# A change to a kernel

A Trainium2 kernel in raw Bass. Each change is traced through the code before it is run; then its result is given, and at the end why.

## The inputs

From the reference program:

~~~python
D_MODEL = 2048
BATCH = 1
SEQ = 256
DEPTH = 1
D_HGRN = D_MODEL // 2
HGRN_HEAD_DIM = 128
HGRN_HEADS = D_HGRN // HGRN_HEAD_DIM
D_CONV = D_MODEL - D_HGRN
D_MIX = D_HGRN + D_CONV
CONV_WIDTH = 3
CHUNK = 64
D_FF = -(-8 * D_MODEL // (3 * 256)) * 256
EPS = 1e-6
SPLIT_SIZES = (D_HGRN, D_HGRN, D_HGRN, D_HGRN, D_HGRN, D_CONV, D_CONV, D_CONV)
D_IN_PROJ = sum(SPLIT_SIZES)
SPLIT_OFFSETS = [int(o) for o in np.cumsum(SPLIT_SIZES)[:-1]]
N_HEADS_MLA = 8
Q_LORA_RANK = 512
KV_LORA_RANK = 512
QK_NOPE_DIM = 128
QK_ROPE_DIM = 64
QK_HEAD_DIM = QK_NOPE_DIM + QK_ROPE_DIM
V_HEAD_DIM = 128
MLA_WIDTH = N_HEADS_MLA * V_HEAD_DIM
N_HEADS_SB = 8
SB_HEAD_DIM = 128
SB_WIDTH = N_HEADS_SB * SB_HEAD_DIM
D_FF_2 = -(-8 * D_MODEL // (3 * 256)) * 256
D_IN = Q_LORA_RANK + KV_LORA_RANK + QK_ROPE_DIM + 3 * SB_WIDTH + 2 * D_MODEL
Q_BLOCK = 128
ROPE_THETA = 10000.0
_drawn_inputs = setup_inputs
def setup_inputs(seed=0):
    out = dict(first_inputs(seed))
    for name, value in second_inputs(seed + 1).items():
        if name != "x":
            out[name + "_2"] = value
    return out
def setup_inputs(seed=0):
    import zlib
    import numpy as np
    out = dict(_drawn_inputs(seed))
    spreads = {}
    factors = {'hgrn_norm_w': 6.934,
     'ffn_norm_w': 4.356,
     'final_norm_w': 2.677,
     'g_norm1_2': 7.138,
     'g_norm2_2': 4.209,
     'g_q_latent_2': 8.0,
     'g_kv_latent_2': 8.0,
     'g_q_head_2': 8.0,
     'g_k_head_2': 8.0}
    for name, (base, spread) in spreads.items():
        noise = np.random.default_rng([zlib.crc32(name.encode()), seed]).standard_normal(out[name].shape)
        drawn = base * np.exp(spread * noise) if base else spread * noise
        out[name] = __import__('jax').numpy.asarray(drawn.astype(out[name].dtype))
    for name, factor in factors.items():
        out[name] = (out[name] * factor).astype(out[name].dtype)
    return out
~~~

## The kernel

This version passes the check below. Parts that the changes do not touch are left out, as marked.

~~~python
from contextlib import ExitStack
import numpy as np
import concourse.bass as bass
from concourse import mybir
F32 = mybir.dt.float32
F32R = mybir.dt.float32r
U8 = mybir.dt.uint8
ALU = mybir.AluOpType
ACT = mybir.ActivationFunctionType
AX_X = mybir.AxisListType.X
ds = bass.ds
P = 128
S = 256
TT = S // P
D = 2048
KT = D // P
NB = 512
CK = 2
RING = 4
ADA_RING = 2
EPS = 1e-6
# ... lines 22 to 26 left out
GROUPS = HEADS // GH_HEADS
GW = GH_HEADS * P
LEVELS = 7
NOPE, ROPE, VD = 128, 64, 128
QH = NOPE + ROPE
LAT = 512
C_PE, C_SB, C_GA = 2 * LAT, 2 * LAT + ROPE, 2 * LAT + ROPE + 3 * DH
C_KV = HEADS * QH
TRI = 3 * P
ADA = 6 * D // NB
# ... lines 37 to 44 left out
    before = (r < t).astype(np.float32)
# ... lines 46 to 53 left out
    half = ROPE // 2
# ... lines 55 to 58 left out
def later(i):
    return not isinstance(i, int) or i > 0
class Count:
    def __init__(self, eng, sem):
        self.eng, self.sem, self.n, self.shift = eng, sem, 0, 0
    def done(self, ins):
        ins.then_inc(self.sem, 1)
        self.n += 1
        self.eng.wait_ge(self.sem, self.n + self.shift)
    def enter(self, i, first, per):
        self.shift, self.start, self.per = (i - first) * per, self.n, per
    def leave(self, rounds):
        assert self.n - self.start == self.per, (self.n - self.start, self.per)
        self.n, self.shift = self.start + self.per * rounds, 0
def build_program(nc, a, out):
    V, A, T = nc.vector, nc.scalar, nc.tensor
    with ExitStack() as ctx:
        def sb(name, shape, dt=F32, stack=ctx):
            return stack.enter_context(nc.sbuf_tensor(name, shape, dt))
        def sem(name):
            return ctx.enter_context(nc.semaphore(name))
        ada = sb("ada", [P, ADA * 4])
        raw = sb("raw", [P, RING, CK, NB])
        hi = sb("hi", [P, RING, CK, NB], F32R)
        lo = sb("lo", [P, RING, CK, NB], F32R)
        op_hi = sb("op_hi", [P, KT, S], F32R)
        op_lo = sb("op_lo", [P, KT, S], F32R)
# ... lines 86 to 101 left out
        small = sb("small", [P, 6, 32])
        mod = sb("mod", [P, KT])
        ident = plain[:, 0:P]
        after = plain[:, P:2 * P]
# ... lines 106 to 112 stand in the diff
            op2_hi = sb("op2_hi", [P, 4, S], F32R, stack=use)
            op2_gap = sb("op2_gap", [P, 7 * 8 * P], stack=use)
# ... lines 115 to 125 left out
            xw2 = sb("xw2", [P, TT, D], stack=use)
# ... lines 127 to 137 left out
            xn = sb("xn", [P, TT, D], stack=use)
            stage = sb("stage", [P, 2, CK, S], stack=use)
# ... lines 140 to 143 left out
            gt_row = sb("gt_row", [P, D], stack=use)
# ... lines 145 to 162 left out
                gt_tmp = sb("gt_tmp", [P, TT, NB], stack=inner)
            f_g = sb("f_g", [P, TT, NB], stack=use)
            f_a = sb("f_a", [P, TT, NB], stack=use)
            f_hi = sb("f_hi", [P, 2, CK, S], F32R, stack=use)
            f_lo = sb("f_lo", [P, 2, CK, S], F32R, stack=use)
# ... lines 168 to 198 left out
        with ExitStack() as use:
            acc = use.enter_context(nc.psum_tensor("acc", [P, 2, TT, NB], F32))
            tp = use.enter_context(nc.psum_tensor("tp", [P, 2, NB], F32))
            aux = use.enter_context(nc.psum_tensor("aux", [P, 2, NB], F32))
# ... lines 203 to 210 left out
        hi_ready, lo_ready = sem("hi_ready"), sem("lo_ready")
        chunk_used = sem("chunk_used")
# ... lines 213 to 217 left out
        sq_done, var_ready, root_ready, norm_ready = sem("squares_done"), sem("variance_ready"), sem("root_ready"), sem("norm_ready")
        tp_ready, stage_ready, op_ready = sem("transposed"), sem("stage_ready"), sem("operand_ready")
        s_out = sem("out_stored")
# ... lines 221 to 228 stand in the diff
        w_ada = chunks(a["w_ada_2"][0])
        CH, BL = {}, {}
# ... lines 231 to 237 left out
        OG = {}
# ... lines 239 to 242 left out
        def sp_chunk(sp, c, i, per, src, n=NB):
            if c >= RING or later(i):
                sp.wait_ge(lo_ready, i * per + c - RING + 1)
            sp.dma_start(raw[:, c % RING, :, 0:n], src).then_inc(raw_ready[c % RING], 16)
        def act_chunk(act, c, i, per, n=NB):
            k = c % RING
            act.wait_ge(raw_ready[k], i * (per // RING * 16) + 16 * (c // RING) + 16)
            if c >= RING or later(i):
                act.wait_ge(chunk_used, i * per + c - RING + 1)
            A.activation(hi[:, k, :, 0:n], raw[:, k, :, 0:n], ACT.Copy).then_inc(hi_ready, 1)
        def dve_chunk(dve, c, i, per, n=NB):
            k = c % RING
            dve.wait_ge(hi_ready, i * per + c + 1)
            V.tensor_tensor(lo[:, k, :, 0:n], raw[:, k, :, 0:n], hi[:, k, :, 0:n].bitcast(F32),
                            ALU.subtract).then_inc(lo_ready, 1)
        def pe_chunk(pe, c, i, per, into, kt, first, last, n=NB, left=(op_hi, op_lo), half=None, late=None):
            k = c % RING
            pe.wait_ge(lo_ready, i * per + c + 1)
            for t in range(TT):
                for kk in range(CK):
                    if late is not None and t == 0 and kk == 1:
                        pe.wait_ge(op_ready, late)
                    lh, ll = (o[:, kt + kk, t * P:(t + 1) * P] for o in left)
                    dst = into[:, t, 0:n]
                    T.matmul(dst, lh, hi[:, k, kk, 0:n], start=first and kk == 0, stop=False)
                    T.matmul(dst, lh, lo[:, k, kk, 0:n], start=False, stop=False)
                    mm = T.matmul(dst, ll, hi[:, k, kk, 0:n], start=False, stop=last and kk == CK - 1)
# ... lines 270 to 275 stand in the diff
        def turns(eng, n, body):
            body(0)
# ... lines 278 to 285 left out
        def sp_pairs(sp, name, n, src, also=None):
            def pair(i):
                for m in range(2):
                    for k in range(8):
                        sp_chunk(sp, CH[name] + 8 * m + k, i, 16, src(i, m, k))
# ... lines 291 to 297 stand in the diff
                if k == 0:
# ... lines 299 to 306 stand in the diff
            def pair(i):
# ... lines 308 to 322 left out
        def block_done(eng, name, i, m, parts=8):
            eng.wait_ge(chunk_used, i * (2 * parts) + CH[name] + parts * (m + 1))
        def norm_squares_only(act, n, t, src=None, into=None):
# ... lines 326 to 338 left out
        def norm_begin(dve, cd, n):
            dve.wait_ge(sq_done, TT * (n + 1))
            ss, v, r = (small[:, j, 0:TT] for j in (0, 1, 2))
            cd.done(V.tensor_scalar(v, ss, 1.0 / D, EPS, ALU.mult, ALU.add))
            V.reciprocal(r, v).then_inc(var_ready, 1)
        def norm_end(dve, cd, n):
            v, y, tmp = (small[:, j, 0:TT] for j in (1, 3, 4))
            dve.wait_ge(root_ready, n + 1)
            cd.done(V.tensor_tensor(tmp, y, y, ALU.mult))
# ... lines 348 to 383 stand in the diff
                G = g0 + g
                if G >= 2:
                    pe.wait_ge(stage_ready, CK * (G - 1))
# ... lines 387 to 392 left out
        def act_operand(act, g0, n, scale, bias=None, only=None):
            for g in range(n) if only is None else only:
# ... lines 395 to 398 left out
                for kk in range(CK):
                    m = CK * g + kk
                    A.activation(stage[:, G % 2, kk], tp[:, G % 2, kk * S:(kk + 1) * S], ACT.Identity,
                                 scale=scale(m) if scale else 1.0, bias=bias(m) if bias else 0.0).then_inc(stage_ready, 1)
        def dve_operand_by_tile(dve, cd, G, kt):
            for kk in range(CK):
                dve.wait_ge(stage_ready, CK * G + kk + 1)
# ... lines 406 to 411 stand in the diff
                dve.wait_ge(stage_ready, CK * (G + 1))
                cd.done(V.tensor_copy(op_hi[:, kt:kt + CK], stage[:, G % 2]))
                V.tensor_tensor(op_lo[:, kt:kt + CK], stage[:, G % 2], op_hi[:, kt:kt + CK].bitcast(F32),
                                ALU.subtract).then_inc(op_ready, 1)
        def pe_fed(pe, op, n, src):
            pe_operand(pe, OG[op], n, src, only=range(min(2, n)))
            def feed(k):
                if 0 < k and k + 1 < n:
                    pe_operand(pe, OG[op], n, src, only=[k + 1])
                if k < n:
                    pe.wait_ge(op_ready, OG[op] + k + 1)
            return feed
        s_table = sem("tables_loaded")
        def pe_busy(pe, n, width):
            for _ in range(n):
# ... lines 427 to 437 stand in the diff
                        dst = tp[:, G % 2, kk * S + t * P:kk * S + (t + 1) * P]
                        ins = T.transpose(dst, xn[:, t, c:c + P], ident)
# ... lines 440 to 452 stand in the diff
            return lambda k: act_operand(act, OG[op], n, scale, bias, only=[k]) if k < n else None
# ... lines 454 to 513 left out
        def dve_ada_at(dve, cd, n, ring, before=True):
# ... lines 515 to 520 left out
        def pe_ada_at(pe, n, before=True):
# ... lines 522 to 528 left out
        REC = (((4 * DH, ACT.Silu), (DH + NB, ACT.Copy), (2 * DH + NB, ACT.Copy)),
# ... lines 530 to 761 left out
            A.activation(small[:, 3, 0:4], small[:, 2, 0:4], ACT.Sqrt).then_inc(h_sem["root"], 1)
# ... lines 763 to 871 left out
            dve.wait_ge(h_sem["root"], g + 1)
# ... lines 873 to 1054 left out
        LEFT = (((op2_hi, op2_lo), 0), ((op2_hi, op2_lo), 2)) + tuple(((op_hi, op_lo), kt) for kt in (0, 2, 4, 6, 12, 14))
# ... lines 1056 to 1199 left out
        AHEAD = 3
        def act_ahead(act, name, ks):
            for k in ks:
                act_chunk(act, CH[name] + k, 0, 16)
        def dve_ahead(dve, name, ks):
            for k in ks:
                dve_chunk(dve, CH[name] + k, 0, 16)
        def act_gu(act, n, feed, roots=None):
            name, f = f"gu{n}", ff[n]
            p0 = BL[name] % 2
            def pair(i):
                for c, (m, k) in enumerate(pair_order(i)):
                    if m == 0 and not later(i):
                        feed(k)
                    if n == 1 or later(i) or c >= AHEAD:
                        act_chunk(act, CH[name] + c, i, 16)
                    if roots and not later(i):
                        if c in (8, 9):
                            norm_squares_only(act, roots, c - 8)
                        if c == 10:
                            norm_root(act, roots)
                    if c == (9 if later(i) else 13):
                        act.wait_ge(chunk_used, CH[name] + i * 16 + (8 if later(i) else 8 + TOGETHER))
                        if later(i):
                            act.wait_ge(f["ev"], i * 16)
                        elif roots:
                            act.wait_ge(norm_ready, TT * (roots + 1))
                        if roots:
                            for t in range(TT):
                                ins = A.activation(f_g[:, t], acc[:, p0, t], ACT.Silu, scale=small[:, 3, t:t + 1])
                        else:
                            ins = A.activation(f_g[:], acc[:, p0], ACT.Silu)
                        ins.then_inc(f["g"], 1)
                        act.wait_ge(f["g"], i + 1)
                        act.sem_inc(acc_free[p0])
                    if 0 <= c - 3 < TURN and later(i):
                        act_turn(act, n, i - 1, c - 3)
            turns(act, 11, pair)
# ... lines 1238 to 1255 left out
        def dve_gu(dve, cd, n, feed, roots=None, begun=None):
# ... lines 1257 to 1259 left out
            def pair(i, with_ada):
                if with_ada and not isinstance(i, int):
                    cd.enter(i, 1, 9)
                for c, (m, k) in enumerate(pair_order(i)):
# ... lines 1264 to 1279 left out
                    if with_ada:
                        ada_at(i, c)
# ... lines 1282 to 1288 stand in the diff
            gu_turns(dve, n, pair)
        def pe_gu(pe, n, feed):
            name = f"gu{n}"
            def at(with_ada):
                def f(i, k):
# ... lines 1294 to 1296 left out
                        pe_ada(pe, ADA - 1, 0)
                    elif n == 2 and isinstance(i, int) and k == 5:
# ... lines 1299 to 1311 stand in the diff
        def pe_row(pe, n, base):
            pe.wait_ge(ada_kept, base // 4 + 4)
            T.transpose(aux[0:KT, 0, 0:P], ada[:, base:base + KT], ident).then_inc(row_turned, 1)
# ... lines 1315 to 1317 left out
        def pool_row_out(pool, n):
            pool.wait_ge(row_kept, n + 1)
            pool.dma_start(gate_rows[n].rearrange("(k p) -> k p", p=P), gt_row[0:KT, 0:P]).then_inc(row_out, 16)
        def pool_row_in(pool, n):
            pool.wait_ge(row_out, 16 * n + 16)
# ... lines 1323 to 1332 stand in the diff
        def act_dn(act, n):
            f, c0 = ff[n], CH[f"dn{n}"]
            for j in range(STEPS):
                q, kc = dn_at(j)
                if j >= 2:
                    act.wait_ge(chunk_used, c0 + 2 * j - 2)
# ... lines 1339 to 1365 stand in the diff
                        dve_turn(dve, n, 10)
                    if j == 22:
                        readout(0, m)
                if n == 1 and j == 1:
                    dve_ada_keep(dve, A_DN1 - 1, 0)
                s = j - 2
                if n == 1 and s >= 0:
                    if s < DN1_ADA:
                        dve_ada(dve, cd, A_DN1 + s // 8, 0, s % 8, ada_ring2)
                    if s >= 8 and s % 8 == 1:
                        dve_ada_keep(dve, A_DN1 + s // 8 - 1, 0)
                if n == 1 and j == 23:
                    dve_eps_row(cd)
                if n == 1 and j == 24:
                    dve_modulation(dve, cd, 16, C_GN1, 8)
                if n == 1 and j in (32, 36):
                    t = (j - 32) // 4
                    dve.wait_ge(s_row, 16)
                    dve.wait_ge(x_added, 2)
                    dve.wait_ge(chunk_used, c0 + 2 * (30, 34)[t])
                    V.tensor_tensor(xw2[:, t, 0:HALF], x[:, t, 0:HALF], wrow[:, 0:HALF], ALU.mult).then_inc(xw_ready, 1)
# ... lines 1387 to 1392 stand in the diff
            cd.done(V.scalar_tensor_tensor(out=mod[:], in0=ada[:, base:base + KT], scalar=1.0, in1=cols[:, gain:gain + KT], op0=ALU.add, op1=ALU.mult))
        def pe_dn(pe, n, lo_done):
            f, c0, b = ff[n], CH[f"dn{n}"], BL[f"dn{n}"]
# ... lines 1396 to 1412 stand in the diff
        def readout_dn1(dve):
            def f(q, m):
# ... lines 1415 to 1423 left out
                for t in range(TT):
# ... lines 1425 to 1430 left out
                    V.tensor_tensor(xw2[:, t, c], x[:, t, c], wrow[:, c], ALU.mult).then_inc(xw_ready, 1)
                dve.sem_inc(acc_free[p])
            return f
        def act_norm_first(act):
            c2, c3 = slice(2 * NB, 3 * NB), slice(3 * NB, D)
# ... lines 1436 to 1475 stand in the diff
        def all_tiles(ring, c):
            return ring[:, c % RING].rearrange("p a (b n) -> p (a b) n", n=ROPE)
        C2 = CH["in2"]
        G_UP, G_SB, G_GATE, G_PP, G_OUT, G_END = (CH[n] - C2 for n in ("up", "in2b", "in2c", "pp", "out2", "gu2"))
# ... lines 1480 to 1555 left out
        added, tail = sem("added"), sem("last_scaled")
# ... lines 1557 to 1636 left out
        def act_stick(act, g, at):
# ... lines 1638 to 1659 left out
            if at == 14:
                act.wait_ge(sk["o"], g + 1)
                A.activation(y_b[:, 2 * g:2 * g + 2, :], aux[:, :, 0:S], ACT.Copy).then_inc(sk["op"], 1)
        def act_second(act):
# ... lines 1664 to 1673 stand in the diff
                        act_read2(act, n, proj[:, :, n * LAT:(n + 1) * LAT], ACT.Copy)
# ... lines 1675 to 1725 left out
                for b in range(3):
# ... lines 1727 to 1733 stand in the diff
                dve.wait_ge(m_load, 2 * 16)
                cd.done(V.tensor_copy(small[:, 4, 0:TT], m_pos[:]))
# ... lines 1736 to 1755 left out
                    V.tensor_scalar(c, c, small[:, 3, 2 * l + t:2 * l + t + 1], None, ALU.mult).then_inc(lt["ready"], 1)
# ... lines 1757 to 1798 left out
        def dve_stick(dve, cd, g, at):
# ... lines 1800 to 1808 left out
            if at == 11:
                dve.wait_ge(sk["b"], g + 1)
                dve.wait_ge(sk["tail"], g + 1)
                V.tensor_tensor(s_b[:], s_b[:], tp[:, :, 0:TRI], ALU.subtract).then_inc(sk["w"], 1)
            if at == 12:
                dve.wait_ge(sk["e"], g + 1)
# ... lines 1815 to 1829 stand in the diff
                if G == 11:
# ... lines 1831 to 1875 left out
                    dve.sem_inc(ml["root"])
# ... lines 1877 to 1892 left out
                if n is not None and 24 <= n < 32:
# ... lines 1894 to 1898 left out
                    if half:
                        dve.wait_ge(acc_free[p], freed2(n))
                        dve.wait_ge(acc_free[bank2(n - 1)], freed2(n - 1))
                        V.tensor_tensor(gate_cols(j), gate_cols(j), mine, ALU.add).then_inc(gated, 1)
# ... lines 1903 to 1905 left out
                if G_OUT + 1 <= G < G_OUT + 5:
# ... lines 1907 to 1915 stand in the diff
            if j < 2:
                pe.wait_ge(stage_ready, CK * (OG["h2"] + 8))
# ... lines 1918 to 2024 left out
        def pe_second(pe, h2):
            n = 0
            for G in range(G_END):
                c, into = C2 + G, acc[:, bank2(n)]
                if G == 0 or G - 1 in ENDS:
                    pe_acc_wait(pe, B2 + n, 0, 2)
                if G < 8:
                    h2(G)
                if G == 16:
# ... lines 2034 to 2040 stand in the diff
                    pe.wait_ge(lt["split"], kt // 2 + 1)
                    pe_chunk(pe, c, 0, 4, into, kt, k == 0, k == 1, left=(lat_hi, lat_lo))
# ... lines 2043 to 2045 left out
                elif G < G_OUT:
# ... lines 2047 to 2050 left out
                    else:
                        pe.wait_ge(yb_split, k + 1)
                        pe_chunk(pe, c, 0, 4, into, HEADS + CK * k, k == 0, k == 3)
                else:
# ... lines 2055 to 2061 stand in the diff
                    pe_latent(pe, G - 16)
                if G == 21:
# ... lines 2064 to 2080 left out
        dn_lo = {1: sem("dn1_lo"), 2: sem("dn2_lo")}
        block = ctx.enter_context(nc.Block())
        @block.sync
        def _(sp):
# ... lines 2085 to 2089 left out
            sp_dn(sp, 1, w_dn)
            sp_second(sp)
# ... lines 2092 to 2103 stand in the diff
            act_in1(act)
            act_rec(act)
            act_out1(act)
            feed = act_fed(act, "ffn1", 8, col(C_FFN))
            def ffn1_feed(k):
                if k == 4:
                    wait_free(act, "out1")
                feed(k)
            act_gu(act, 1, ffn1_feed, 1)
# ... lines 2113 to 2124 stand in the diff
            cd = Count(dve, s_dve)
            dve_start(dve)
            dve_in1(dve, cd)
            dve_rec(dve, cd)
            last = dve_out1(dve, cd)
# ... lines 2130 to 2136 stand in the diff
                    p = (BL[name] + m) % 2
                    whole = lambda: block_done(dve, name, i, m) if name == "out2" else dn_done(dve, name, i, m)
                    if name == "out2":
                        dve.wait_ge(x1_ready, TT)
                    dve.wait_ge(row_in, 16 if name == "out2" else 32)
                    c = slice(j * NB, (j + 1) * NB)
# ... lines 2143 to 2158 stand in the diff
                    V.tensor_tensor(x[:, :, c], x[:, :, c], gt_tmp[:], ALU.add).then_inc(added, 1)
                    dve.wait_ge(added, q0 + j + 1)
# ... lines 2161 to 2176 stand in the diff
            pe_in1(pe)
            pe_rec(pe)
# ... lines 2179 to 2218 left out
~~~

## The check

Each version is built for the chip and then run in the instruction-level simulator with its race detector on. The run must end, and the outputs must be finite and agree with the reference within bounds. A version can fail by a data race, a semaphore race, a deadlock, NaN or inf, wrong values, a read of memory that it has not written, or a refusal by the build. The simulator fills memory that was never written with NaN and refuses most reads of bytes that still belong to an earlier tile.

## Change 1, to the kernel above

~~~diff
--- before.py
+++ after.py
@@ -106,7 +106,7 @@
         ones = plain[:, 2 * P:3 * P]
         sbmask = plain[:, 3 * P:6 * P]
         quarters = plain[:, 6 * P:7 * P]
-        parts = sb("parts", [P, 2, TT, 4])
+        parts = sb("parts", [P, TT, 8])
         ada_part = sb("ada_part", [P, 16])
         align = sb("align", [P, 32])
         with ExitStack() as use:
@@ -221,8 +221,10 @@
         s_row = sem("row_loaded")
         x_added, xw_ready, part_done = sem("x_block_added"), sem("weighted"), sem("part_squares")
         first_tile, last_square = sem("first_tile_done"), sem("last_square")
-        norm_scaled = sem("norm_scaled_piece")
+        norm_rooted = sem("norm_rooted")
         op_half = sem("operand_first_tile_ready")
+        norm_scaled = [sem(f"norm_scaled_piece_tile{t}") for t in range(TT)]
+        seam_hi, seam_lo = sem("seam_operand_high"), sem("seam_operand_low")
         def chunks(w):
             return w.rearrange("(c k p) n -> c p k n", p=P, k=CK)
         w_in, w_out, w_gu, w_dn = (chunks(a[n][0]) for n in ("w_in", "w_out", "w_gate_up", "w_down"))
@@ -270,6 +272,37 @@
                 if t == 0 and half is not None:
                     mm.then_inc(half, 1)
             mm.then_inc(chunk_used, 1)
+        def pe_last_two(pe, c, into, lefts):
+            def products(t, j, last):
+                k = (c + j) % RING
+                (h, l), kt = lefts[j]
+                for kk in range(CK):
+                    lh, ll = (o[:, kt + kk, t * P:(t + 1) * P] for o in (h, l))
+                    dst = into[:, t]
+                    T.matmul(dst, lh, hi[:, k, kk], start=False, stop=False)
+                    T.matmul(dst, lh, lo[:, k, kk], start=False, stop=False)
+                    mm = T.matmul(dst, ll, hi[:, k, kk], start=False, stop=last and kk == CK - 1)
+                return mm
+            pe.wait_ge(lo_ready, c + 1)
+            products(0, 0, False)
+            pe.wait_ge(lo_ready, c + 2)
+            products(0, 1, True).then_inc(first_tile, 1)
+            products(1, 0, False).then_inc(chunk_used, 1)
+            products(1, 1, True).then_inc(chunk_used, 1)
+        def pe_seam_chunk(pe, c, i, per, into, n, G):
+            k = c % RING
+            pe.wait_ge(lo_ready, i * per + c + 1)
+            for kk in range(CK):
+                pe.wait_ge(seam_hi, CK * (n - 1) + kk + 1)
+                for t in range(TT):
+                    lh = op_hi[:, kk, t * P:(t + 1) * P]
+                    T.matmul(into[:, t], lh, hi[:, k, kk], start=kk == 0, stop=False)
+                    T.matmul(into[:, t], lh, lo[:, k, kk], start=False, stop=False)
+            for kk in range(CK):
+                pe.wait_ge(*((seam_lo, n) if kk == 0 else (op_ready, G + 1)))
+                for t in range(TT):
+                    mm = T.matmul(into[:, t], op_lo[:, kk, t * P:(t + 1) * P], hi[:, k, kk], start=False, stop=False)
+            mm.then_inc(chunk_used, 1)
         def pe_acc_wait(pe, b, i, per):
             if b >= 2 or later(i):
                 pe.wait_ge(acc_free[b % 2], i * (per // 2) + b // 2)
@@ -291,7 +324,7 @@
                         if also:
                             also(i, 8 * m + k)
             turns(sp, n, pair)
-        def pe_pair(pe, name, i, at=None, parts=8, kt0=0, feed=None, late=None):
+        def pe_pair(pe, name, i, at=None, parts=8, kt0=0, feed=None, seam=None):
             order = pair_order(i) if feed else [(m, k) for m in range(2) for k in range(parts)]
             for c, (m, k) in enumerate(order):
                 b = BL[name] + m
@@ -299,8 +332,10 @@
                     pe_acc_wait(pe, b, i, 2)
                 if feed and m == 0 and not later(i):
                     feed(k)
-                pe_chunk(pe, CH[name] + c, i, 2 * parts, acc[:, b % 2], kt0 + CK * k, k == 0, k == parts - 1,
-                         late=late if c == 0 and not later(i) else None)
+                if seam and c == 0 and not later(i):
+                    pe_seam_chunk(pe, CH[name], 0, 2 * parts, acc[:, b % 2], *seam)
+                else:
+                    pe_chunk(pe, CH[name] + c, i, 2 * parts, acc[:, b % 2], kt0 + CK * k, k == 0, k == parts - 1)
                 if at:
                     at(i, c)
         def split_pairs(eng, chunk, name, n, readout, parts=8, at=None, feed=None):
@@ -348,36 +383,43 @@
             cd.done(V.scalar_tensor_tensor(out=tmp, in0=v, scalar=-0.5, in1=tmp, op0=ALU.mult, op1=ALU.mult))
             cd.done(V.scalar_tensor_tensor(out=y, in0=tmp, scalar=1.5, in1=y, op0=ALU.add, op1=ALU.mult))
         HALF = D // 2
-        def part_squares(act, src, kind, t, j, c, junk, n):
-            A.activation(junk[:, 0:c.stop - c.start], src[:, t, c], ACT.Square, accum_out=parts[:, kind, t, j:j + 1]).then_inc(part_done, 1)
+        def part_squares(act, src, t, j, c, junk, n, scale=1.0):
+            A.activation(junk[:, 0:c.stop - c.start], src[:, t, c], ACT.Square, scale=scale, accum_out=parts[:, t, j:j + 1]).then_inc(part_done, 1)
             act.wait_ge(part_done, n)
         def root_table(act):
             A.activation(small[:, 4, 31:32], cols[:, 0:1], ACT.Sqrt)
-        def act_norm_root(act, n, w):
+        def act_norm_root(act, n, r, scale, eps):
             act.wait_ge(var_ready, n)
-            A.activation(small[:, 3, 0:w], small[:, 2, 0:w], ACT.Sqrt).then_inc(root_ready, 1)
-        def dve_norm_root(dve, cd, n, w):
-            v, r, y, tmp = (small[:, j, 0:w] for j in (1, 2, 3, 4))
-            V.reciprocal(r, v).then_inc(var_ready, 1)
+            A.activation(small[:, 2, r], small[:, 0, r], ACT.Sqrt, scale=scale, bias=eps).then_inc(root_ready, 1)
+        def dve_norm_sum(dve, r, columns):
+            V.tensor_reduce(small[:, 0, r], parts[:, :, columns], AX_X, ALU.add).then_inc(var_ready, 1)
+        def dve_norm_root(dve, cd, n, r, scale, eps):
+            ss, v, root, y, tmp = (small[:, j, r] for j in range(5))
+            dve.wait_ge(var_ready, n)
+            cd.done(V.tensor_scalar(v, ss, -0.5 * scale, -0.5 * eps, ALU.mult, ALU.add))
             dve.wait_ge(root_ready, n)
+            cd.done(V.reciprocal(y, root))
             cd.done(V.tensor_tensor(tmp, y, y, ALU.mult))
-            cd.done(V.scalar_tensor_tensor(out=tmp, in0=v, scalar=-0.5, in1=tmp, op0=ALU.mult, op1=ALU.mult))
-            cd.done(V.scalar_tensor_tensor(out=y, in0=tmp, scalar=1.5, in1=y, op0=ALU.add, op1=ALU.mult))
+            cd.done(V.tensor_tensor(tmp, v, tmp, ALU.mult))
+            V.scalar_tensor_tensor(out=y, in0=tmp, scalar=1.5, in1=y, op0=ALU.add, op1=ALU.mult).then_inc(norm_rooted, 1)
+            dve.wait_ge(norm_rooted, n - 2)
         SPREAD = (0, CK * P, 2 * CK * P, 4 * CK * P, D)
         def spread_of(g):
             return max(j for j in range(4) if SPREAD[j] <= g * CK * P)
         def dve_norm_spread(dve, src, js):
             for j in js:
                 c = slice(SPREAD[j], SPREAD[j + 1])
-                for t in range(TT):
-                    V.tensor_scalar(xn[:, t, c], src[:, t, c], small[:, 3, t:t + 1], None, ALU.mult).then_inc(norm_scaled, 1)
-        def dve_second_steps(dve, name, src):
+                V.tensor_scalar(xn[:, 0, c], src[:, 0, c], small[:, 3, 0:1], None, ALU.mult).then_inc(norm_scaled[0], 1)
+        def act_norm_spread(act, src, js):
+            for j in js:
+                c = slice(SPREAD[j], SPREAD[j + 1])
+                A.activation(xn[:, 1, c], src[:, 1, c], ACT.Copy, scale=small[:, 3, 1:2]).then_inc(norm_scaled[1], 1)
+        def dve_second_steps(dve, name, src, chunk_at):
             def after(g):
-                if g == 0:
-                    dve_norm_spread(dve, src, [2])
+                if g < 2:
+                    dve_norm_spread(dve, src, [g + 2])
+                if g == chunk_at:
                     dve_chunk(dve, CH[name] + 2, 0, 16)
-                if g == 1:
-                    dve_norm_spread(dve, src, [3])
             return after
         def pe_operand(pe, g0, n, src, only=None):
             for g in range(n) if only is None else only:
@@ -406,6 +448,18 @@
                 cd.done(V.tensor_copy(op_hi[:, kt + kk], stage[:, G % 2, kk]))
                 V.tensor_tensor(op_lo[:, kt + kk], stage[:, G % 2, kk], op_hi[:, kt + kk].bitcast(F32),
                                 ALU.subtract).then_inc(op_ready if kk == CK - 1 else op_half, 1)
+        def act_seam_operand(act, G, shift):
+            act.wait_ge(tp_ready, G + 1)
+            for dst, ready in ((op_hi, seam_hi), (stage[:, G % 2], stage_ready)):
+                for kk in range(CK):
+                    A.activation(dst[:, kk], tp[:, G % 2, kk * S:(kk + 1) * S], ACT.Identity,
+                                 scale=mod[:, kk:kk + 1], bias=ada[:, shift + kk:shift + kk + 1]).then_inc(ready, 1)
+        def dve_seam_operand(dve, n, G):
+            dve.wait_ge(seam_hi, CK * n)
+            for kk in range(CK):
+                dve.wait_ge(stage_ready, CK * G + kk + 1)
+                V.tensor_tensor(op_lo[:, kk], stage[:, G % 2, kk], op_hi[:, kk].bitcast(F32),
+                                ALU.subtract).then_inc(op_ready if kk == CK - 1 else seam_lo, 1)
         def dve_operand(dve, cd, g0, n, kt0, only=None):
             for g in range(n) if only is None else only:
                 G, kt = g0 + g, kt0 + CK * g
@@ -427,11 +481,12 @@
                 T.matmul(aux[:, 0, 0:width], ident, plain[:, 0:width], start=True, stop=True)
         def pe_normed(pe, op, n):
             pe.wait_ge(s_table, 2 * 16)
-            pe_busy(pe, 5, NB)
+            pe_busy(pe, 3, NB)
             def operand(g):
                 G = OG[op] + g
                 pe.wait_ge(stage_ready, CK * (G - 1))
-                pe.wait_ge(norm_scaled, TT * (4 * (n - 1) + spread_of(g) + 1))
+                for t in range(TT):
+                    pe.wait_ge(norm_scaled[t], 4 * (n - 1) + spread_of(g) + 1)
                 for kk in range(CK):
                     for t in range(TT):
                         c = (CK * g + kk) * P
@@ -440,13 +495,10 @@
                 ins.then_inc(tp_ready, 1)
             operand(0)
             operand(1)
-            pe_busy(pe, 1, NB)
             def feed(k):
                 if 0 < k < 7:
                     operand(k + 1)
-                if k == 0:
-                    pe.wait_ge(op_half, n + 1)
-                elif k < 8:
+                if 0 < k < 8:
                     pe.wait_ge(op_ready, OG[op] + k + 1)
             return feed
         def act_fed(act, op, n, scale, bias=None):
@@ -1282,7 +1334,7 @@
                     elif n == 2 and isinstance(i, int) and c == 2:
                         dve_ada_keep(dve, ADA - 1, 0)
                     elif n == 2 and isinstance(i, int) and c == 6:
-                        dve.wait_ge(added, 5)
+                        dve.wait_ge(added, 6)
                         dve_row(dve, 1)
                 if with_ada and not isinstance(i, int):
                     cd.leave(10 if n == 1 else 3)
@@ -1299,13 +1351,19 @@
                         pe_row(pe, 1, 80)
                 return f
             gu_turns(pe, n, lambda i, with_ada: pe_pair(pe, name, i, at(with_ada), feed=feed,
-                                                                late=OG["ffn2"] + 1 if n == 2 else None))
+                                                                seam=(2, OG["ffn2"]) if n == 2 else None))
             if n == 1:
                 pe_ada(pe, A_DN1 - 1, 0)
         STEPS = 44
         DN1_ADA = 5 * 8
         def dn_at(j):
             return j // 22, j % 22
+        def dn_chunks(j):
+            if j < STEPS - 2:
+                return [(2 * j + m, j, m) for m in range(2)]
+            if j == STEPS - 2:
+                return [(2 * j, j, 0)]
+            return [(2 * j - 1, j, 0), (2 * j, j - 1, 1), (2 * j + 1, j, 1)]
         row_out, row_in = sem("gate_row_stored"), sem("gate_row_spread")
         row_turned, row_kept = sem("gate_row_transposed"), sem("gate_row_kept")
         gate_rows = nc.dram_tensor("gate_rows", (2, D), F32, kind="Internal").ap()
@@ -1323,10 +1381,10 @@
             pool.dma_start(gt_row[:], gate_rows[n].unsqueeze(0).to_broadcast([P, D])).then_inc(row_in, 16)
         def sp_dn(sp, n, w):
             for j in range(STEPS):
-                q, kc = dn_at(j)
-                for m in range(2):
+                for c, step, m in dn_chunks(j):
+                    q, kc = dn_at(step)
                     c0 = (2 * q + m) * NB
-                    sp_chunk(sp, CH[f"dn{n}"] + 2 * j + m, 0, 4, w[kc][:, :, c0:c0 + NB])
+                    sp_chunk(sp, CH[f"dn{n}"] + c, 0, 4, w[kc][:, :, c0:c0 + NB])
                 s = j - 2
                 if n == 1 and 0 <= s < DN1_ADA:
                     sp_ada(sp, A_DN1 + s // 8, 0, s % 8, ada_ring2)
@@ -1339,27 +1397,27 @@
                 if q == 0 and kc % 2 == 0:
                     act.wait_ge(f["ev"], 8 * (kc + 2))
                 A.activation(f_hi[:, j % 2], hid[:, 2 * kc:2 * kc + 2, :], ACT.Copy).then_inc(f["sp"], 1)
-                for m in range(2):
-                    act_chunk(act, c0 + 2 * j + m, 0, 4)
+                for c, _, m in dn_chunks(j):
+                    act_chunk(act, c0 + c, 0, 4)
                     if m == 0 and 0 <= j - 2 < TURN:
                         act_turn(act, n, 10, j - 2)
                 if n == 1 and j in (34, 35):
                     if j == 34:
                         root_table(act)
                         act.wait_ge(x_added, 2)
-                    part_squares(act, x, 0, j - 34, 0, slice(0, HALF), xn[:, 0], 1 + j - 34)
+                    part_squares(act, x, j - 34, 0, slice(0, HALF), xn[:, 0], 1 + j - 34, ROOT_EPS)
                 if n == 1 and j in (36, 38):
                     t = (j - 36) // 2
                     act.wait_ge(xw_ready, t + 1)
-                    part_squares(act, xw2, 1, t, 0, slice(0, HALF), xn[:, 0], 3 + t)
+                    part_squares(act, xw2, t, 3, slice(0, HALF), xn[:, 0], 3 + t)
         def dve_dn(dve, cd, n, lo_done, readout, roots=None):
             f, c0 = ff[n], CH[f"dn{n}"]
             for j in range(STEPS):
                 q, kc = dn_at(j)
                 dve.wait_ge(f["sp"], j + 1)
                 V.tensor_tensor(f_lo[:, j % 2], hid[:, 2 * kc:2 * kc + 2, :], f_hi[:, j % 2].bitcast(F32), ALU.subtract).then_inc(lo_done, 1)
-                for m in range(2):
-                    dve_chunk(dve, c0 + 2 * j + m, 0, 4)
+                for c, _, m in dn_chunks(j):
+                    dve_chunk(dve, c0 + c, 0, 4)
                     if j == 1 and m == 0:
                         dve_product(dve, n, 10, roots)
                     if j == 1 and m == 1:
@@ -1387,6 +1445,8 @@
             if n == 1:
                 dve_ahead(dve, "in2", range(1))
             readout(1, 0)
+            if n == 1:
+                dve_ahead(dve, "in2", range(1, 2))
             readout(1, 1)
         def dve_modulation(dve, cd, base, gain, kept):
             dve.wait_ge(ada_kept, kept)
@@ -1396,17 +1456,25 @@
             for j in range(STEPS):
                 q, kc = dn_at(j)
                 pe.wait_ge(lo_done, j + 1)
-                for m in range(2):
+                for c, step, m in dn_chunks(j):
                     if kc == 0:
                         pe_acc_wait(pe, b + 2 * q + m, 0, 2)
-                    pe_chunk(pe, c0 + 2 * j + m, 0, 4, acc[:, (b + m) % 2], 0, kc == 0, kc == 21, left=(f_hi[:, j % 2], f_lo[:, j % 2]),
+                    if j == STEPS - 1 and m == 1:
+                        continue
+                    pe_chunk(pe, c0 + c, 0, 4, acc[:, (b + m) % 2], 0, kc == 0, kc == 21, left=(f_hi[:, step % 2], f_lo[:, step % 2]),
                              half=first_tile if j == STEPS - 1 else None)
+                if j == STEPS - 1:
+                    pe_last_two(pe, c0 + 2 * j, acc[:, (b + 1) % 2], [((f_hi[:, step % 2], f_lo[:, step % 2]), 0) for step in (j - 1, j)])
                 s = j - 2
                 if n == 1 and 0 <= s < DN1_ADA and s % 8 == 7:
                     pe_ada(pe, A_DN1 + s // 8, 0)
         def dn_done(dve, name, q, m):
-            dve.wait_ge(chunk_used, CH[name] + 44 * q + 43 + m)
+            dve.wait_ge(chunk_used, CH[name] + 44 * q + 43 + m - (q == 1 and m == 0))
         EPS_ROW = small[:, 5, 12:16]
+        ROOT_EPS = EPS ** 0.5
+        EPS_FIRST, EPS_SECOND = EPS_ROW[:, 0:1], EPS_ROW[:, TT:TT + 1]
+        H3 = (slice(3 * NB, 3 * NB + NB // 2), slice(3 * NB + NB // 2, D))
+        HB = (slice(0, NB // 2), slice(NB // 2, NB))
         def dve_eps_row(cd):
             cd.done(V.memset(EPS_ROW[:, 0:TT], EPS * EPS))
             cd.done(V.memset(EPS_ROW[:, TT:2 * TT], EPS))
@@ -1436,40 +1504,45 @@
             junk = xn[:, 0]
             for t in range(TT):
                 act.wait_ge(x_added, 3 + t)
-                part_squares(act, x, 0, t, 1, c2, junk, 5 + 2 * t)
+                part_squares(act, x, t, 1, c2, junk, 5 + 2 * t, ROOT_EPS)
                 act.wait_ge(xw_ready, 3 + t)
-                part_squares(act, xw2, 1, t, 1, c2, junk, 6 + 2 * t)
+                part_squares(act, xw2, t, 4, c2, junk, 6 + 2 * t)
             act.wait_ge(x_added, 5)
-            part_squares(act, x, 0, 0, 2, c3, junk, 9)
+            part_squares(act, x, 0, 2, c3, junk, 9, ROOT_EPS)
             act.wait_ge(xw_ready, 5)
-            part_squares(act, xw2, 1, 0, 2, c3, junk, 10)
+            part_squares(act, xw2, 0, 5, c3, junk, 10)
             act.wait_ge(x_added, 6)
-            part_squares(act, x, 0, 1, 2, c3, junk, 11)
-            act_norm_root(act, 3, 4)
+            part_squares(act, x, 1, 2, c3, junk, 11, ROOT_EPS)
+            act_norm_root(act, 3, slice(0, TT), 1.0 / D, EPS_FIRST)
+            act.wait_ge(norm_rooted, 1)
+            act_norm_spread(act, xw2, (0, 1))
         def dve_norm_first(dve, cd):
             dve.wait_ge(xw_ready, 6)
             w = xw2[:, 1, 3 * NB:]
             V.scalar_tensor_tensor(out=xn[:, 1, 0:NB], in0=w, scalar=1.0, in1=w, op0=ALU.mult, op1=ALU.mult,
-                                   accum_out=parts[:, 1, 1, 2:3]).then_inc(last_square, 1)
+                                   accum_out=parts[:, 1, 5:6]).then_inc(last_square, 1)
             dve.wait_ge(last_square, 1)
             dve.wait_ge(part_done, 11)
-            ss, w, v = small[:, 0], small[:, 0, 0:4], small[:, 1, 0:4]
-            cd.done(V.tensor_reduce(ss[:, 2:6], parts[:, :, :, 0:3].rearrange("p k t j -> p (k t) j"), AX_X, ALU.add))
-            cd.done(V.scalar_tensor_tensor(out=ss[:, 0:2], in0=ss[:, 2:4], scalar=EPS, in1=ss[:, 4:6], op0=ALU.mult, op1=ALU.add))
-            cd.done(V.scalar_tensor_tensor(out=v, in0=w, scalar=1.0 / D, in1=EPS_ROW, op0=ALU.mult, op1=ALU.add))
-            dve_norm_root(dve, cd, 3, 4)
+            dve_norm_sum(dve, slice(0, TT), slice(0, 6))
+            dve_norm_root(dve, cd, 3, slice(0, TT), 1.0 / D, EPS * EPS)
             dve_norm_spread(dve, xw2, (0, 1))
         def act_norm_second(act):
-            for t in range(TT):
-                act.wait_ge(added, 4 + t)
-                part_squares(act, x, 0, t, 3, slice(3 * NB, D), xn[:, 1], 18 + t)
-            act_norm_root(act, 4, TT)
+            act.wait_ge(added, 4)
+            part_squares(act, x, 0, 3, slice(3 * NB, D), xn[:, 1], 18)
+            act.wait_ge(added, 5)
+            part_squares(act, x, 1, 3, H3[0], xn[:, 1], 19)
+            act_norm_root(act, 5, slice(0, TT), 1.0 / D, EPS_SECOND)
+            act.wait_ge(norm_rooted, 3)
+            act_norm_spread(act, x, (0, 1))
         def dve_norm_second(dve, cd):
+            dve.wait_ge(added, 6)
+            w = x[:, 1, H3[1]]
+            V.scalar_tensor_tensor(out=xn[:, 0, HALF:HALF + NB // 2], in0=w, scalar=1.0, in1=w, op0=ALU.mult, op1=ALU.mult,
+                                   accum_out=parts[:, 1, 4:5]).then_inc(last_square, 1)
+            dve.wait_ge(last_square, 2)
             dve.wait_ge(part_done, 11 + 8)
-            ss, v = small[:, 0, 0:TT], small[:, 1, 0:TT]
-            cd.done(V.tensor_reduce(ss, parts[:, 0], AX_X, ALU.add))
-            cd.done(V.tensor_scalar(v, ss, 1.0 / D, EPS, ALU.mult, ALU.add))
-            dve_norm_root(dve, cd, 4, TT)
+            dve_norm_sum(dve, slice(0, TT), slice(0, 5))
+            dve_norm_root(dve, cd, 5, slice(0, TT), 1.0 / D, EPS)
             dve_norm_spread(dve, x, (0, 1))
         w_in2, w_out2, w_gu2, w_dn2 = (chunks(a[n][0]) for n in ("w_in_2", "w_out_2", "w_ffn_in_2", "w_ffn_out_2"))
         w_uq, w_ukv, w_pa, w_pb = (chunks(a[n][0]) for n in ("w_uq_2", "w_ukv_2", "w_proj_mla_2", "w_proj_sb_2"))
@@ -1664,10 +1737,18 @@
             h2 = lambda g: act_operand(act, OG["h2"], 8, lambda m: mod[:, m:m + 1], lambda m: ada[:, m:m + 1], only=[g])
             merged = lambda g: act_operand(act, OG["merged"], 8, None, only=[g])
             for G in range(G_END):
-                if G < 8:
+                if G == 0:
+                    act_seam_operand(act, OG["h2"], 0)
+                elif G < 8:
                     h2(G)
+                if G == 1:
+                    act_norm_spread(act, xw2, (2,))
+                    act_ahead(act, "in2", range(2, AHEAD))
+                    act_norm_spread(act, xw2, (3,))
                 if G >= AHEAD:
                     act_chunk(act, C2 + G, 0, 4)
+                if G == 8:
+                    act_norm_root(act, 4, slice(TT, 2 * TT), 1.0 / (EPS * D), EPS_SECOND)
                 n = ENDS.get(G - 3)
                 if n is not None:
                     if n < 2:
@@ -1727,7 +1808,7 @@
                     if G == G_OUT + 8 * b + 11:
                         act.wait_ge(added, b + 1)
                         for t in range(TT):
-                            part_squares(act, x, 0, t, b, slice(b * NB, (b + 1) * NB), xn[:, 1], 12 + 2 * b + t)
+                            part_squares(act, x, t, b, slice(b * NB, (b + 1) * NB), xn[:, 1], 12 + 2 * b + t)
         def dve_angles(dve, cd, part):
             r, n, tmp = m_ang[:, 2], m_ang[:, 3], m_ang[:, 0]
             if part == 0:
@@ -1815,15 +1896,19 @@
                 V.tensor_tensor(s_b[:], s_b[:], heads_of(sbmask), ALU.mult).then_inc(sk["a"], 1)
         def dve_second(dve, cd, out_readout):
             merged = lambda g: dve_operand(dve, cd, OG["merged"], 8, 0, only=[g])
-            after = dve_second_steps(dve, "in2", xw2)
+            after = dve_second_steps(dve, "in2", xw2, 1)
             for G in range(G_END):
                 if G == 0:
-                    dve_operand_by_tile(dve, cd, OG["h2"], 0)
+                    dve_seam_operand(dve, 1, OG["h2"])
                 elif G < 8:
                     dve_operand(dve, cd, OG["h2"], 8, 0, only=[G])
                 after(G)
                 if G >= AHEAD:
                     dve_chunk(dve, C2 + G, 0, 4)
+                if G == 7:
+                    dve_norm_sum(dve, slice(TT, 2 * TT), slice(0, 3))
+                if G == 8:
+                    dve_norm_root(dve, cd, 4, slice(TT, 2 * TT), 1.0 / (EPS * D), EPS)
                 if G in (9, 10):
                     t = G - 9
                     V.tensor_scalar(x[:, t], xw2[:, t], small[:, 3, TT + t:TT + t + 1], None, ALU.mult).then_inc(x1_ready, 1)
@@ -1907,9 +1992,10 @@
                     merged(4 + G - (G_OUT + 1))
                 if G == G_OUT + 14:
                     dve_modulation(dve, cd, 64, C_GN2, 20)
+                    cd.done(V.memset(parts[:, 0, 4:5], 0.0))
                 if n is not None and 32 <= n:
                     out_readout((n - 32) // 2, n % 2)
-            dve_ahead(dve, "gu2", range(1))
+            dve_ahead(dve, "gu2", range(2))
             out_readout(1, 1)
         def pe_latent(pe, j):
             pe.wait_ge(lt["ready"], 2 * (j // 2) + 2)
@@ -2034,7 +2120,10 @@
                     pe_key_product(pe, c, B2 + n)
                 elif G < G_UP:
                     k = G % 8 if G < 16 else G - 17
-                    pe_chunk(pe, c, 0, 4, into, CK * k, k == 0, k == 7, late=OG["h2"] + 1 if G == 0 else None)
+                    if G == 0:
+                        pe_seam_chunk(pe, c, 0, 4, into, 1, OG["h2"])
+                    else:
+                        pe_chunk(pe, c, 0, 4, into, CK * k, k == 0, k == 7)
                 elif G < G_SB:
                     k = (G - G_UP) % 2
                     kt = CK * k + (0 if G - G_UP < 6 else 4)
@@ -2055,7 +2144,10 @@
                     k = (G - G_OUT) % 8
                     if G < G_OUT + 8:
                         pe.wait_ge(op_ready, OG["merged"] + k + 1)
-                    pe_chunk(pe, c, 0, 4, into, CK * k, k == 0, k == 7, half=first_tile if G == G_END - 1 else None)
+                    if G == G_END - 2:
+                        pe_last_two(pe, c, into, [((op_hi, op_lo), CK * (k + j)) for j in range(2)])
+                    elif G < G_END - 2:
+                        pe_chunk(pe, c, 0, 4, into, CK * k, k == 0, k == 7)
                 if G in ENDS:
                     n += 1
                 if 16 <= G < 16 + LG:
@@ -2092,12 +2184,12 @@
             sp_gu(sp, 2, w_gu2)
             sp_dn(sp, 2, w_dn2)
             for j in range(3):
-                sp.wait_ge(added, 5 + j + 1)
+                sp.wait_ge(added, 6 + j + 1)
                 sp.dma_start(out[0][:, j * NB:(j + 1) * NB].rearrange("(t p) n -> p t n", p=P), x[:, :, j * NB:(j + 1) * NB]).then_inc(s_out, 16)
-            for t in range(TT):
-                sp.wait_ge(added, 9 + t)
-                sp.dma_start(out[0][t * P:(t + 1) * P, 3 * NB:], x[:, t, 3 * NB:]).then_inc(s_out, 16)
-            sp.wait_ge(s_out, 80)
+            for i, (t, cx) in enumerate(((0, slice(3 * NB, D)), (1, H3[0]), (1, H3[1]))):
+                sp.wait_ge(added, 10 + i)
+                sp.dma_start(out[0][t * P:(t + 1) * P, cx], x[:, t, cx]).then_inc(s_out, 16)
+            sp.wait_ge(s_out, 96)
         @block.scalar
         def _(act):
             act_start(act)
@@ -2113,12 +2205,20 @@
             act_dn(act, 1)
             act_ahead(act, "in2", range(2))
             act_norm_first(act)
-            act_ahead(act, "in2", range(2, AHEAD))
             act_second(act)
             act_ahead(act, "gu2", range(2))
             act_norm_second(act)
-            act_ahead(act, "gu2", range(2, AHEAD))
-            act_gu(act, 2, act_fed(act, "ffn2", 8, lambda m: mod[:, m:m + 1], lambda m: ada[:, 48 + m:49 + m]))
+            ffn2 = act_fed(act, "ffn2", 8, lambda m: mod[:, m:m + 1], lambda m: ada[:, 48 + m:49 + m])
+            def ffn2_feed(k):
+                if k == 0:
+                    act_seam_operand(act, OG["ffn2"], 48)
+                else:
+                    ffn2(k)
+                if k < 2:
+                    act_norm_spread(act, x, (k + 2,))
+                if k == 0:
+                    act_ahead(act, "gu2", range(2, AHEAD))
+            act_gu(act, 2, ffn2_feed)
             act_dn(act, 2)
         @block.vector
         def _(dve):
@@ -2130,7 +2230,6 @@
             dve_gu(dve, cd, 1, dve_fed(dve, cd, "ffn1", 8), 1, last)
             dve_dn(dve, cd, 1, dn_lo[1], readout_dn1(dve), 1)
             dve_norm_first(dve, cd)
-            dve_ahead(dve, "in2", range(1, 2))
             def readout2(name, q0):
                 def f(i, m):
                     j = 2 * i + m
@@ -2143,16 +2242,16 @@
                     if j < 3:
                         whole()
                     if j == 3:
-                        for t in range(TT):
-                            if t == 0:
+                        for piece, (t, cx, ca) in enumerate([(0, c, slice(0, NB))] + [(1, H3[h], HB[h]) for h in range(2)]):
+                            if piece == 0:
                                 dve.wait_ge(first_tile, 3 if name == "out2" else 5)
                             else:
                                 whole()
-                            V.tensor_tensor(gt_tmp[:, t], acc[:, p, t], gt_row[:, c], ALU.mult).then_inc(tail, 1)
-                            dve.wait_ge(tail, (0 if name == "out2" else TT) + t + 1)
-                            V.tensor_tensor(x[:, t, c], x[:, t, c], gt_tmp[:, t], ALU.add).then_inc(added, 1)
+                            V.tensor_tensor(gt_tmp[:, t, ca], acc[:, p, t, ca], gt_row[:, cx], ALU.mult).then_inc(tail, 1)
+                            dve.wait_ge(tail, (0 if name == "out2" else 3) + piece + 1)
+                            V.tensor_tensor(x[:, t, cx], x[:, t, cx], gt_tmp[:, t, ca], ALU.add).then_inc(added, 1)
                         dve.sem_inc(acc_free[p])
-                        dve.wait_ge(added, q0 + j + TT)
+                        dve.wait_ge(added, q0 + j + 3)
                         return
                     V.tensor_tensor(gt_tmp[:], acc[:, p], gt_row[:, c].unsqueeze(1).to_broadcast([P, TT, NB]), ALU.mult).then_inc(acc_free[p], 1)
                     dve.wait_ge(acc_free[p], (BL[name] + j) // 2 + 1)
@@ -2161,16 +2260,15 @@
                 return f
             dve_second(dve, cd, readout2("out2", 0))
             dve_norm_second(dve, cd)
-            dve_ahead(dve, "gu2", range(1, 2))
-            after = dve_second_steps(dve, "gu2", x)
+            after = dve_second_steps(dve, "gu2", x, 0)
             def ffn2_feed(k):
                 if k == 0:
-                    dve_operand_by_tile(dve, cd, OG["ffn2"], 0)
+                    dve_seam_operand(dve, 2, OG["ffn2"])
                 elif k < 8:
                     dve_operand(dve, cd, OG["ffn2"], 8, 0, only=[k])
                 after(k)
             dve_gu(dve, cd, 2, ffn2_feed)
-            dve_dn(dve, cd, 2, dn_lo[2], readout2("dn2", 5))
+            dve_dn(dve, cd, 2, dn_lo[2], readout2("dn2", 6))
         @block.tensor
         def _(pe):
             pe_start(pe)
~~~

### Trace

1. The diff in order.
 - `parts` becomes `[P, TT, 8]` (16 floats either way).
 - New semaphores: `norm_rooted`, `norm_scaled[0..1]`, `seam_hi`, `seam_lo`.
 - `pe_last_two` and `pe_seam_chunk` are added on `acc`, `hi`, `lo`, `op_hi`, `op_lo`. `pe_pair` takes `seam`.
 - `part_squares` takes a scale. `act_norm_root`, `dve_norm_sum` and `dve_norm_root` are rewritten on `small` rows 0 to 4.
 - The spread of `xn` is split: DVE does tile 0, ACT tile 1.
 - `act_seam_operand` and `dve_seam_operand` are added. `pe_normed` loses its `op_half` wait and some busy matmuls.
 - `dn_chunks` reorders the last two down steps. `dn_done` changes.
 - Norms first and second are rewritten, and the second is renumbered from 4 to 5. `in2` and `gu2` ahead-chunks move, and norm 4 moves to G=7/8.
 - The out2/dn2 readout has three pieces, so `added`, `tail` and `s_out` counts shift.

2. `dn_chunks`: j=41 gives 82, 83. j=42 gives `(84,42,0)`. j=43 gives `(85,43,0),(86,42,1),(87,43,1)`. SP, ACT and DVE all walk this list, so chunk numbers stay consecutive and each weight slice follows `dn_at(step)`. PE runs 84 and 85, skips m=1, and calls `pe_last_two` at c0+86 with steps 42 and 43, which are `f_hi` slots 0 and 1. No step 44 overwrites slot 0. Slot 1 is rewritten for j=43 after `chunk_used` reaches c0+84, which covers 82 and 83, the last readers. This closes.

3. Can `pe_last_two` starve the ring? It needs chunk 87 in `lo` before it releases 86. ACT's chunk 87 waits `chunk_used` c0+84 and SP's waits `lo_ready` c0+84; both are earlier. In dn1 DVE then does in2 chunk 88 (ACT needs 85), `readout(1, 0)` at 86 by `- (q == 1 and m == 0)`, and chunk 89 (ACT needs 86). Chunks 0 to 85 make 86, so nothing is circular.

4. `first_tile`: dn1 gives 1 (chunk 85 through `half`) and 2 (`pe_last_two`), out2 gives 3, dn2 gives 4 and 5. The readout waits `3 if name == "out2" else 5`. Tile 0 and tile 1 are each one 2 KiB bank (512 fp32), so DVE reads bank t=0 while PE writes another. The Trainium skill's PSUM page keys collisions to bank and quadrant; there is none here. The `chunk_used` increments sit on the two tile-1 products, after the tile-0 reads of the same slots; matmuls complete in program order.

5. out2: G_END-2 has k=6, so the lefts are kt 12 and 14; G_END-1 issues no products but still advances `n`. `dve_ahead(dve, "gu2", range(2))` needs ACT's chunk C2+G_END+1, whose wait is `chunk_used` C2+G_END-2. Chunks through G_END-3 satisfy it without the last pair.

6. Seam chunk: `seam_hi` gets 2 per seam. For n=1 PE waits 1 and 2; for n=2 it waits 3 and 4. `seam_lo` gets 1 per seam and `op_ready` gets 1, so `G + 1` is right. Start is set only for kk=0's first product in each tile's own bank; the rest accumulate. All three product kinds occur for both kk and both t.

7. ACT now writes `op_hi[:, 0:2]`. Is that ordered after PE's older reads? `act.wait_ge(tp_ready, G + 1)` is met by a transpose PE issues after the older matmuls, and PE completes in order. Is `stage[:, G % 2]` free of DVE's older read? PE had waited `op_ready` for every group of the preceding operand (`pe.wait_ge(op_ready, OG["merged"] + k + 1)` before ffn2, the fed wait for ffn1 before h2), so `tp_ready` carries that. DVE reads `op_hi` only after `seam_hi` reaches 2n. A ScalarE F32R output already exists in `act_chunk`, and PSUM input with [P,1] scale and bias is legal there.

8. `parts` for norm 3: columns 0, 1, 2 hold EPS times x squares and 3, 4, 5 hold xw2 squares. `part_done`: 1, 2 at j=34, 35; 3, 4 at 36, 38; 5 to 8; 9; 10; 11. Column 5 of tile 1 is DVE's, closed by `last_square` 1. Every column 0 to 5 of both tiles is written. The mean plus EPS² matches the old formula. Norm 4 sums columns 0:3 with scale 1/(EPS·D) and bias EPS, which undoes the factor.

9. Norm 5: columns 0 to 2 come from counts 12 to 17, column 3 from 18 and 19. Column 4 of tile 1 comes from DVE. Is column 4 of tile 0 stale? `cd.done(V.memset(parts[:, 0, 4:5], 0.0))` clears it. Tile 1 is split as 256 + 256, adding to the full quarter.

10. Newton: v holds -0.5(scale·ss+eps), y=1/root, tmp=v·y², y=(tmp+1.5)y. That is the same refinement. Each DVE step waits `cd` or `norm_rooted`. `var_ready`, `root_ready` run 3, 4, 5; `norm_rooted` runs 1, 2, 3, with ACT waiting 1 and 3. The bias row was memset at dn1 j=23 and reaches ACT through `var_ready`.

11. Norm 4 late in `small[:, :, 2:4]`: DVE sums at G=7, ACT roots at G=8 after a chunk needing only `chunk_used` C2+5, DVE finishes before reading `small[:, 3, TT + t]` at G=9. The `m_pos` copy uses `small[:, 4, 0:TT]`, disjoint from tmp. Latent scales use row 3 columns 0:4; latent 1 ends at G=15 and ACT reads it at G=18, after x1 is made. The latent squares' own lines are left out.

12. Spread: each `norm_scaled[t]` gets 4 per norm from one engine; PE waits 4(n-1)+spread+1. Groups 0 and 1 need pieces 0 and 1, made before the seam. Group 2 needs piece 2, which ACT makes at G=1 after `h2(1)`, whose transpose was already issued. Is there a cycle? None: feed(1) on PE follows only the seam chunk. In gu2 ACT makes piece 2 at feed 0 and piece 3 at feed 1; PE needs piece 3 at group 4. ACT's chunk 2 precedes chunk 3, and DVE takes it at `chunk_at` 1 and 0 respectively.

13. Junk writes: ACT squares on `xn[:, 0]` end before DVE's tile-0 spread through `part_done` 11. DVE's junk in `xn[:, 1, 0:NB]` ends before ACT's tile-1 spread through `norm_rooted` 1. In norm second the junk tiles swap, and each engine later rewrites its own junk tile after its own wait.

14. `added`: out2 gives 1 to 6, dn2 gives 7 to 12. SP waits 7, 8, 9, then 10, 11, 12; six DMAs give 96. `dve_row` waits 6. `tail` runs 1 to 3, then 4 to 6. The pieces' tile-and-column slices are disjoint, so a store of one piece does not meet the next add.

15. Weighing: no counter, slot or bank failed in the printed lines. The riskiest new access is ACT's write of `op_hi` and `stage` without its own `op_ready` wait; `act.wait_ge(tp_ready, G + 1)` closes it through PE's earlier waits. What remains uncertain is other users of `small` columns 2:4 and the omitted callers. The forecast is that the version passes.

Verdict before the run: it passes the check (chance of passing: 82 in 100).

### Result

The version passed the check. It also gave the right result on a Trainium2 chip.

## Why change 1 passed

A near version deadlocked:

~~~text
DeadlockException: Deadlock detected!
simulate(): machine quiescent with 15 timeline(s) still parked — deadlock:
  Core 0: DVE waits for PE, PE waits for DVE.
  The program has branches, so an instruction said to be still to come may never run.
  Core 0: DVE is stuck at I-8098 (TensorTensor, kernel.py:2250): chunk_used (Sem115) is 631 an
~~~

From that version to this one:

~~~diff
--- before.py
+++ after.py
@@ -2243,11 +2243,11 @@
                         whole()
                     if j == 3:
-                        for i, (t, cx, ca) in enumerate([(0, c, slice(0, NB))] + [(1, H3[h], HB[h]) for h in range(2)]):
-                            if i == 0:
+                        for piece, (t, cx, ca) in enumerate([(0, c, slice(0, NB))] + [(1, H3[h], HB[h]) for h in range(2)]):
+                            if piece == 0:
                                 dve.wait_ge(first_tile, 3 if name == "out2" else 5)
                             else:
                                 whole()
                             V.tensor_tensor(gt_tmp[:, t, ca], acc[:, p, t, ca], gt_row[:, cx], ALU.mult).then_inc(tail, 1)
-                            dve.wait_ge(tail, (0 if name == "out2" else 3) + i + 1)
+                            dve.wait_ge(tail, (0 if name == "out2" else 3) + piece + 1)
                             V.tensor_tensor(x[:, t, cx], x[:, t, cx], gt_tmp[:, t, ca], ALU.add).then_inc(added, 1)
                         dve.sem_inc(acc_free[p])
~~~

The easiest break is the three-piece readout for `j == 3`. `whole` is a lambda that reads `i` when called: `block_done(dve, name, i, m) if name == "out2" else dn_done(dve, name, i, m)`. Python binds closure names late, and this code rule decides the case. The passing line `for piece, (t, cx, ca) in enumerate(...)` leaves `i` at 1. Both later pieces of out2 then wait for `CH[name] + 16 + 8 * 2`, which is CH+32, the end of out2.

The near version enumerated with `i`. Piece 1 still saw 1, but piece 2 saw 2 and waited for CH+48, sixteen chunks into gu2. PE cannot run these: its gu2 seam needs the normed operand, and DVE makes tile 0 of that in `dve_norm_second`, after this readout. The message fits: DVE stuck on `chunk_used`, at a TensorTensor on kernel.py:2250. Counted from the small diff, that is the `gt_tmp` multiply after `whole()`. PE also waiting for DVE points to out2 rather than dn2, likely, since the message is cut before the target. In dn2 the same name would ask for 88 + 44 = 132 chunks past its start, where there are 88 (not run).

The trace in hindsight. The forecast was right. Steps 4 and 14 covered this readout, but checked only `first_tile`, the banks, where the `chunk_used` increments sit, `tail`, `added`, the store counts and the column slices. Neither expanded `whole()` nor asked which `i` it sees, so the risk that the near version's deadlock exposes was not closed, and step 15 named another access as riskiest. Recounted: readout (1,0) of dn waits for 86, `added` runs to 12, six stores give 96. The pass settles, for the checker, step 15's doubt about `small` columns 2:4 and the omitted callers; step 11 leaned in part on left-out latent lines. The chip run also gave the right result.

To carry over. When a change adds a loop around a call to a lambda defined earlier in the function, check whether the loop variable rebinds a name the lambda reads, and recompute the semaphore target on every trip.
